# A change to a kernel

A Trainium2 kernel in raw Bass. Each change is traced through the code before it is run; then its result is given, and at the end why.

## The inputs

From the reference program:

~~~python
D_MODEL = 1024
BATCH = 1
SEQ = 512
DEPTH = 1
GRID_W = 64
CTX_LEN = 256
RET_HEADS = 8
RET_QK_DIM = 64
RET_V_DIM = 128
RET_QK_WIDTH = RET_HEADS * RET_QK_DIM
RET_V_WIDTH = RET_HEADS * RET_V_DIM
CHUNK = 128
ROPE_BASE = 10000.0
FOURIER_GROUPS = 4
FOURIER_GROUP_DIM = 128
FOURIER_WIDTH = FOURIER_GROUPS * FOURIER_GROUP_DIM
Q_OFF = 0
K_OFF = Q_OFF + RET_QK_WIDTH
V_OFF = K_OFF + RET_QK_WIDTH
G_OFF = V_OFF + RET_V_WIDTH
F_OFF = G_OFF + RET_V_WIDTH
IN_COLS = F_OFF + FOURIER_WIDTH
N_BRANCHES = 2
FFN_DIM = 2816
CONV_W = 3
N_MOD = 6
EPS = 1e-6
A_GROUPS = 8
A_WIDTH = 1024
A_GROUP_DIM = A_WIDTH // A_GROUPS
N_HEADS = 16
N_KV_HEADS = 4
HEAD_DIM = 64
B_WIDTH = N_HEADS * HEAD_DIM
KV_WIDTH = N_KV_HEADS * HEAD_DIM
WINDOW = 128
BLOCK = 128
N_EXPERTS = 16
CAPACITY_FACTOR = 2
D_EXPERT = 2048
OFF_U = 0
OFF_VA = OFF_U + A_WIDTH
OFF_Q = OFF_VA + A_WIDTH
OFF_K = OFF_Q + B_WIDTH
OFF_VB = OFF_K + KV_WIDTH
OFF_GATE = OFF_VB + KV_WIDTH
_drawn_inputs = setup_inputs
def setup_inputs(seed=0):
    out = dict(first_inputs(seed))
    for name, value in second_inputs(seed + 1).items():
        if name != "x":
            out[name + "_2"] = value
    return out
def setup_inputs(seed=0):
    import zlib
    import numpy as np
    out = dict(_drawn_inputs(seed))
    spreads = {}
    factors = {'b_mod': 4.787,
     'norm1_w': 4.223,
     'b_branch_gate': 8.0,
     'norm2_w': 3.28,
     'conv_b': 8.0,
     'ctx_2': 8.0,
     'c_ctx_2': 6.144,
     'b_ada_2': 5.752,
     'norm1_g_2': 8.0,
     'b_merge_gate_2': 8.0,
     'gmlp_ln_g_2': 8.0,
     'gmlp_ln_b_2': 8.0,
     'b_spatial_2': 8.0,
     'attn_sink_2': 8.0,
     'w_proj_b_2': 3.289,
     'norm2_g_2': 8.0}
    for name, (base, spread) in spreads.items():
        noise = np.random.default_rng([zlib.crc32(name.encode()), seed]).standard_normal(out[name].shape)
        drawn = base * np.exp(spread * noise) if base else spread * noise
        out[name] = __import__('jax').numpy.asarray(drawn.astype(out[name].dtype))
    for name, factor in factors.items():
        out[name] = (out[name] * factor).astype(out[name].dtype)
    return out
~~~

## The kernel

This version passes the check below. Parts that the changes do not touch are left out, as marked.

~~~python
from contextlib import ExitStack
import numpy as np
import concourse.bass as bass
from concourse import mybir
F32 = mybir.dt.float32
F32R = mybir.dt.float32r
ALU = mybir.AluOpType
ACT = mybir.ActivationFunctionType
AX = mybir.AxisListType
P = 128
D = 1024
KT = D // P
L = 512
TT = L // P
LC = 256
CT = LC // P
SLOTS = 6
RAW = 3
HIGH = 3
SLOT = 4096
EPS = 1e-6
H1, DK, DV = 8, 64, 128
FFN = 2816
FT = FFN // P
# ... lines 25 to 31 stand in the diff
PAIRS = NE // 2
FQ = DE // 512
STEPS = 4
PAIR_CHUNKS = 6 * STEPS
# ... lines 36 to 39 left out
CONST = {}
_n = 0
for _name, _w in (("ident", 128), ("swap1", 128), ("swap2", 128), ("mask", 256), ("iota", 64),
                  ("age", 4), ("modsel", 2), ("routesel", NE)):
    CONST[_name] = (_n, _n + _w)
# ... lines 45 to 50 stand in the diff
    def add(self, name, by, width=1):
        if width == 2 and len(self.units) % 2:
            self.units.append(None)
        i = len(self.tiles)
        assert name not in self.where, name
        nth = sum(1 for t in self.tiles if t[1] == by) + 1
        self.tiles.append((name, by, len(self.units), nth, width))
        self.where[name] = i
        self.units += [i] * width
    def bank(self, name):
        return self.tiles[self.where[name]][2] % 8
    def before(self, name):
        _, _, u, _, w = self.tiles[self.where[name]]
        need = {}
        for v in range(u, u + w):
            for back in range(v - 8, -1, -8):
                if self.units[back] is not None:
                    _, by, _, nth, _ = self.tiles[self.units[back]]
# ... lines 69 to 71 left out
def plan_banks():
# ... lines 73 to 171 left out
    rope("q2", 8)
# ... lines 173 to 177 left out
    for t in range(TT):
        b.add(("vb", t), "A")
    for i in range(2):
# ... lines 181 to 194 stand in the diff
    norm("n4")
    b.add("routeT", "A")
    b.add("router", "D")
# ... lines 198 to 209 left out
def build_two_blocks(nc, x, c, ctx, c_ctx, w_mod, b_mod, norm1_w, w_in, ret_decay_f, ret_decay_b,
# ... lines 211 to 218 left out
    with es:
        def sb(name, *shape):
            return es.enter_context(nc.sbuf_tensor(name, [P, *shape], F32))
# ... lines 222 to 225 left out
        slots, slots_r = zip(*(two_types(f"weights{i}", SLOT) for i in range(SLOTS)))
# ... lines 227 to 235 left out
        small = sb("small", 160)
        ps = es.enter_context(nc.psum_tensor("ps", [P, 8 * 512], F32))
        def const(name):
            a, b = CONST[name]
            return cst[:, a:b]
        ident = const("ident")
        eps_col = small[:, 0:1]
        def at(off, *dims, rounded=False):
            n = int(np.prod(dims))
            assert off + n <= AW, (off, n)
            v = (arena_r if rounded else arena)[:, off:off + n]
            if len(dims) == 2:
                v = v.rearrange("p (a b) -> p a b", a=dims[0])
            if len(dims) == 3:
                v = v.rearrange("p (a b c) -> p a b c", a=dims[0], b=dims[1])
            if len(dims) == 4:
                v = v.rearrange("p (a b c d) -> p a b c d", a=dims[0], b=dims[1], c=dims[2])
            return v
        def slot(i, k):
            return slots[i % SLOTS][:, :].rearrange("p (k n) -> p k n", k=k)
        names = """landed0 landed1 landed2 landed3 landed4 landed5 chunk_free tile_full freed_a freed_d consts_in
            vecs_in bcast_in dve_chain pool_chain ones_ready silu_ready mods_ready high_ready low_ready
# ... lines 258 to 265 stand in the diff
        FREED = {"A": S["freed_a"], "D": S["freed_d"]}
        def tile(name):
            w = banks.tiles[banks.where[name]][4]
            k = banks.bank(name)
            return ps[:, k * 512:k * 512 + 512 * w]
        filled = []
        def claim(pe, name):
            for by, count in banks.before(name):
                pe.wait_ge(FREED[by], count)
            return tile(name)
        def fill(name, last):
            assert banks.where[name] == len(filled), name
            filled.append(name)
            last.then_inc(S["tile_full"], 1)
        def wait_full(eng, name):
            eng.wait_ge(S["tile_full"], banks.where[name] + 1)
            return tile(name)
        evacuated = {"A": 0, "D": 0}
        def free(name, by, last):
            _, b, _, nth, _ = banks.tiles[banks.where[name]]
            evacuated[by] += 1
            assert b == by and nth == evacuated[by], name
            if last is None:
                nc.vector.sem_inc(FREED[by], 1)
            else:
                last.then_inc(FREED[by], 1)
        def wait_freed(eng, name):
            _, by, _, nth, _ = banks.tiles[banks.where[name]]
            eng.wait_ge(FREED[by], nth)
# ... lines 295 to 356 left out
        gate_split = split.index(chunk_at["m2", "gate", "a", 0])
        def high_slot(i):
            return HIGH + i % 2
        def next_splits(issued, name):
            n = chunk_at[name]
            ahead = [i for i, m in enumerate(split) if m > n][:1]
            upto = ahead[0] + 1 if ahead and split[ahead[0]] <= n + 2 else len([m for m in split if m <= n])
# ... lines 364 to 453 left out
        q2 = at(4096, KT, L)
        kdup = at(8192, NKV, L)
        krot = at(10240, 2, L)
        rope_cs2 = at(11264, 2, L)
        raw2 = at(12288, 2, L)
# ... lines 459 to 470 stand in the diff
        xe = at(12288, KT, P)
        y_sb = at(13312, D)
        rt_work = at(15360, L)
# ... lines 474 to 476 left out
        aff = at(17408, TT, NE)
# ... lines 478 to 484 left out
        decay = small[:, 8:24]
        sink = small[:, 24:40]
        ea = small[:, 64:80]
# ... lines 488 to 498 stand in the diff
            sp.dma_start(cst[:, :], consts).then_inc(S["consts_in"], 16)
            rows = [
                (0, V1["c"], c), (0, V1["c_ctx"], c_ctx), (0, V1["norm1"], norm1_w), (0, V1["norm2"], norm2_w),
# ... lines 502 to 512 left out
            for k, v in enumerate((ret_decay_f[0], ret_decay_b[0])):
                sp.dma_start(small[:, 8 + 8 * k:16 + 8 * k], v.partition_broadcast(P)).then_inc(S["bcast_in"], 16)
            sp.dma_start(small[:, 24:40], attn_sink_2[0].partition_broadcast(P)).then_inc(S["bcast_in"], 16)
# ... lines 516 to 531 left out
            def load(it, m):
# ... lines 533 to 538 left out
                sp.dma_start(slots[m % SLOTS][:, :], src).then_inc(S[f"landed{m % SLOTS}"], 16)
# ... lines 540 to 556 left out
        def _(pe):
# ... lines 558 to 811 left out
            for cc in range(TT):
                pe.wait_ge(S["ln_ready"], cc + 1)
                for g in range(NG):
                    t = claim(pe, ("mix", g)) if cc == 0 else tile(("mix", g))
                    last = pe.matmul(t[:, cc * P:(cc + 1) * P], va[:, cc, g * P:(g + 1) * P], ws_t[:, g, :],
                                     start=True, stop=True)
                    if cc == TT - 1:
                        fill(("mix", g), last)
            roped("q2", ("in2", 4), 0, 4, "swap2", raw2)
            roped("q2", ("in2", 5), 4, 4, "swap2", raw2, first=lambda: swap("q2", 3, "swap2", raw2))
            swap("q2", 7, "swap2", raw2)
            roped("k2", ("in2", 6), 0, 2, "swap2", raw2)
            swap("k2", 1, "swap2", raw2)
            token_tiles(("in2", 6), [("vb", t) for t in range(TT)], h_parts, c0=256, width=256)
# ... lines 826 to 877 stand in the diff
            pe.wait_ge(S["router_in"], 16)
            r = claim(pe, "routeT")
            for k in range(KT):
# ... lines 881 to 884 left out
            fill("routeT", last)
            r = claim(pe, "router")
# ... lines 887 to 894 left out
            pe.wait_ge(S["aff_ready"], 1)
# ... lines 896 to 899 left out
            pe.wait_ge(S["rank_ready"], 1)
# ... lines 901 to 904 left out
            pe.wait_ge(S["wsel_ready"], TT - 2)
# ... lines 906 to 925 left out
            def widen(it, j, first, full):
                wa, wb = expert_chunk(it, first + 2 * j, 2), expert_chunk(it, first + 2 * j + 1, 2)
                b0 = 0 if first == 0 else 4
# ... lines 929 to 992 left out
        def _(act_e):
# ... lines 994 to 1009 left out
            def norm_affine(m, dst, width, a, shift, high=None, nth=None):
                for k in range(KT + 1):
                    if k < KT:
                        act_e.wait_ge(S["scaled"], KT * m + k + 1)
                        A(dst[:, k, 0:width], dst[:, k, 0:width], ACT.Identity, bias=shift(k), scale=a(k)).then_inc(
# ... lines 1015 to 1017 left out
            def round_h(nth, k, high, src):
                act_e.wait_ge(S["h_plain"], KT * nth + k + 1)
                A(high(k, 0, src.shape[2]), src[:, k, :], ACT.Copy).then_inc(S["h_rounded"], 1)
            issued = [0]
            def prepare(name):
                for i in next_splits(issued, name):
# ... lines 1024 to 1027 left out
                    A(slots_r[high_slot(i)][:, 0:n], slots[sl][:, 0:n], ACT.Copy).then_inc(S["high_ready"], 1)
# ... lines 1029 to 1042 left out
            def branch_highs(tag, p):
                for k in range(branches[tag][p][1]):
                    A((h_high, h_low)[p][:, k, :], branch_views[tag][p][:, k, :], ACT.Copy).then_inc(
                        S["branch_high"], 1)
            def merge_gates(tag, vi):
                for i, (kind, part, nq) in enumerate(MERGE):
                    prepare((tag, kind, part, nq))
                    if kind == "gate":
                        first = 8 if (tag == "m1") == (part == "a") else 0
                        for n in range(4):
                            col = V1["b_gate"] + first + 4 * nq + n
                            copy_out((tag, "gate", part, nq, n), merge_views[tag]["ab".index(part)][:, 4 * nq + n, :],
                                     ACT.Sigmoid, bias=cols[:, vi, col:col + 1])
                    if i == 3:
                        if tag == "m1":
                            wait_freed(act_e, ("z", FG - 1))
                        else:
                            act_e.wait_ge(S["ya_ready"], NG)
                        branch_highs(tag, 0)
                    if i == 4:
# ... lines 1063 to 1069 stand in the diff
                        for k in range(KT):
                            act_e.wait_ge(S["merged_ready"], (0 if tag == "m1" else KT) + k + 1)
                            A(h_high[:, k, :], merge_views[tag][0][:, k, :], ACT.Copy).then_inc(S["merged_high"], 1)
                    if tag == "m1":
# ... lines 1074 to 1095 left out
            A(ea, decay, ACT.Exp).then_inc(S["decay_exp"], 1)
            act_e.wait_ge(S["decay_ready"], 1)
            for d in range(2):
                for t in range(CT):
                    c0 = CONST["age"][0] + 2 * d + t
                    A(ctxw[:, d, t, :], lg[:, 8 * d:8 * d + 8], ACT.Exp, scale=cst[:, c0:c0 + 1]).then_inc(
# ... lines 1102 to 1112 left out
            def decayed_queries(j):
# ... lines 1114 to 1116 left out
                A(qdec[:, 0, :], tpos, ACT.Exp, scale=qcol[:, 0, j:j + 1]).then_inc(S["table_in"], 1)
                A(qdec[:, 1, :], tpos, ACT.Exp, scale=qcol[:, 1, j:j + 1],
                  bias=qcol[:, 2, j:j + 1]).then_inc(S["table_in"], 1)
            def decay_table(h):
                if h >= 2:
                    wait_freed(act_e, ("s", h - 2, TT - 1))
                tb, c0, c1 = table[:, h % 2, :], (TT - 1) * P, TT * P
# ... lines 1124 to 1126 left out
                A(tb[:, c0:c1], tb[:, c0:c1], ACT.Exp).then_inc(S["table_exp"], 1)
# ... lines 1128 to 1170 left out
            def round_act(k):
                act_e.wait_ge(S["act_ready"], k + 1 if k < FT - 2 else FT)
                A(act_high(k), act[:, k, :], ACT.Copy).then_inc(S["act_high"], 1)
            for j in range(UPN):
                prepare(("up", j))
                for n in range(4):
                    f = 2 * j + n % 2 + (FT if n >= 2 else 0)
                    t = wait_full(act_e, ("up", j, n))
                    if j:
                        act_e.wait_ge(S["act_ready"], 2 * (j - 1) + 1 + n % 2)
                    A(conv[:, n, :], t, ACT.Identity, bias=cols[:, 2, 44 + f:45 + f],
                      scale=cols[:, 1, 44 + f:45 + f]).then_inc(S["conv_mid"], 1)
                for n in range(2):
                    wait_freed(act_e, ("up", j, n))
                    A(gelu_a[:, n, :], conv[:, n, :], ACT.Gelu_apprx_tanh).then_inc(S["gelu_ready"], 1)
# ... lines 1186 to 1211 left out
            for hh in range(2):
                prepare(("in2", 2 + hh))
                for t in range(TT):
                    copy_out(("va", hh, t), va[:, t, hh * 512:(hh + 1) * 512], ACT.Gelu_apprx_tanh)
                    if hh:
                        act_e.wait_ge(S["ln_stats"], t + 1)
                        A(stats[:, t, 14:15], stats[:, t, 13:14], ACT.Sqrt, bias=eps_col).then_inc(S["ln_root"], 1)
            for i in range(2):
                copy_out(("ws", i), ws_t[:, 4 * i:4 * i + 4, :].rearrange("p a b -> p (a b)"))
            for i in range(8):
                if i % 4 == 0:
                    prepare(("in2", 4 + i // 4))
                rope_raw("q2", i, 8 + i, raw2, HD ** -0.5)
# ... lines 1225 to 1229 left out
            act_e.wait_ge(S["q_ready"], 18)
            for t in range(TT):
                copy_out(("vb", t), vb[:, t, :], width=256)
# ... lines 1233 to 1261 stand in the diff
                    wait_spent(act_e, split[gate_split - 2])
                    wait_full(act_e, ("vc2", CT - 1))
                c = slice(q * SLOT // 4, (q + 1) * SLOT // 4)
                last = A(slots_r[high_slot(gate_split)][:, c], slots[split[gate_split] % RAW][:, c], ACT.Copy)
# ... lines 1266 to 1287 stand in the diff
                copy_out(("wt", q), wsel_t[:, q, :])
            def keep_gathered(it):
                for hh in range(2):
                    act_e.wait_ge(S["xe_full"], 2 * it + hh + 1)
                    A(xe[:, 4 * hh:4 * hh + 4, :].rearrange("p a b -> p (a b)"),
                      ps[:, (6 + hh) * 512:(7 + hh) * 512], ACT.Copy).then_inc(S["xe_ready"], 1)
            keep_gathered(0)
            for it in range(PAIRS):
                free_before = LOOP_FREE + it * PAIR_CHUNKS
                for n in range(FQ):
# ... lines 1298 to 1301 left out
                    A(hmid[:, n * 512:(n + 1) * 512], ps[:, n * 512:(n + 1) * 512], ACT.Silu).then_inc(
                        S["silu_done"], 1)
                for n in range(FQ):
                    act_e.wait_ge(S["hmt_full"], FQ * it + n + 1)
                    A(hmid_t[:, 4 * n:4 * n + 4, :].rearrange("p a b -> p (a b)"),
                      ps[:, n * 512:(n + 1) * 512], ACT.Copy).then_inc(S["hmt_ready"], 1)
# ... lines 1308 to 1310 left out
                for hh in range(2):
                    A(y_sb[:, hh * 512:(hh + 1) * 512], ps[:, (4 + hh) * 512:(5 + hh) * 512],
                      ACT.Copy).then_inc(S["y_ready"], 1)
# ... lines 1314 to 1318 left out
        def _(ve):
            chained = [0]
            def link(ins):
                chained[0] += 1
                ins.then_inc(S["dve_chain"], 1)
                ve.wait_ge(S["dve_chain"], chained[0])
# ... lines 1325 to 1327 left out
            def prepare(name):
                for i in next_splits(issued, name):
                    sl, n = split[i] % RAW, split_words(i)
                    ve.wait_ge(S["high_ready"], i + 1)
                    ve.tensor_tensor(slots_r[sl][:, 0:n], slots[sl][:, 0:n],
                                     slots_r[high_slot(i)][:, 0:n].bitcast(F32), ALU.subtract).then_inc(
# ... lines 1334 to 1387 left out
                free(name, "D", ve.tensor_tensor(dst.rearrange("p (h e) -> p h e", e=DV), t,
                                                 wide(negmean[:, 4:8].unsqueeze(2), P, 4, DV), ALU.add))
# ... lines 1390 to 1413 left out
                        free(name, "D", ve.tensor_tensor(v, t, v, ALU.mult))
# ... lines 1415 to 1427 left out
                    free(name, "D", ve.scalar_tensor_tensor(xT[:, n, :], t, cc[:, gate + n, 0:1], xT[:, n, :],
                                                            ALU.mult, ALU.add))
# ... lines 1430 to 1487 left out
            free("S", "D", ve.tensor_copy(state[:, :, :, :].rearrange("p d j e -> p (d j e)"), t))
# ... lines 1489 to 1520 left out
            for j in range(UPN):
                prepare(("up", j))
                for n in range(4):
                    f = 2 * j + n % 2 + (FT if n >= 2 else 0)
                    ve.wait_ge(S["conv_mid"], 4 * j + n + 1)
# ... lines 1526 to 1532 left out
                for n in range(2):
                    ve.wait_ge(S["gelu_ready"], 2 * j + n + 1)
                    ve.tensor_tensor(act[:, 2 * j + n, :], gelu_a[:, n, :], conv[:, 2 + n, :],
                                     ALU.mult).then_inc(S["act_ready"], 1)
# ... lines 1537 to 1560 left out
            for t in range(TT):
# ... lines 1562 to 1565 left out
                ve.bn_aggr(stats[:, t, 12:14], stats[:, t, 0:12]).then_inc(S["ln_stats"], 1)
                ve.wait_ge(S["ln_stats"], t + 1)
# ... lines 1568 to 1570 left out
                ve.wait_ge(S["ln_root"], t + 1)
                link(ve.reciprocal(stats[:, t, 14:15], stats[:, t, 14:15]))
                ve.scalar_tensor_tensor(va[:, t, :], va[:, t, :], stats[:, t, 14:15], ln_rows[:, 1, :],
                                        ALU.mult, ALU.add).then_inc(S["ln_ready"], 1)
            for g in range(NG):
                t = wait_full(ve, ("mix", g)).rearrange("p (c q) -> p c q", q=P)
                if g >= 2:
                    ve.wait_ge(S["ya_ready"], g - 1)
# ... lines 1579 to 1581 left out
            ve.wait_ge(S["ya_ready"], NG)
            for i in range(8):
                if i % 4 == 0:
                    prepare(("in2", 4 + i // 4))
                rope_sum("q2", i, 8 + i, rope_cs2, rsin2, rcos2, q2[:, i, :])
# ... lines 1587 to 1589 left out
                rope_sum("k2", i, 16 + i, rope_cs2, rsin2, rcos2, krot[:, i, :])
            ve.wait_ge(S["q_ready"], 18)
            for kv in range(NKV):
                for o in (0, 64):
# ... lines 1594 to 1599 stand in the diff
                    for o in (0, 64):
# ... lines 1601 to 1637 stand in the diff
                c = slice(q * SLOT // 4, (q + 1) * SLOT // 4)
                last = ve.tensor_tensor(slots_r[sl][:, c], slots[sl][:, c],
                                        slots_r[high_slot(gate_split)][:, c].bitcast(F32), ALU.subtract)
# ... lines 1641 to 1656 stand in the diff
            r = wait_full(ve, "router")[:, 0:TT * NE].rearrange("p (t e) -> p t e", e=NE)
            top = rt_small[:, 0:TT]
# ... lines 1659 to 1668 stand in the diff
                S["aff_ready"], 1)
            free("affT", "D", ve.tensor_copy(aff_t[0:NE, :], wait_full(ve, "affT")[0:NE, :]))
            wait_freed(ve, "affT")
            src = aff_t[0:NE, :]
            for i in range(CAP // 8):
                link(ve.max(top8[0:NE, :], src))
                link(ve.match_replace(out=rt_work[0:NE, :], in_to_replace=top8[0:NE, :], in_values=src,
                                      imm_value=-1.0))
                src = rt_work[0:NE, :]
            link(ve.tensor_tensor(chosen[0:NE, :], rt_work[0:NE, :], aff_t[0:NE, :], ALU.not_equal))
            link(ve.tensor_tensor_scan(rank[0:NE, :], chosen[0:NE, :], chosen[0:NE, :], 0.0, ALU.add, ALU.bypass))
            link(ve.tensor_tensor(rank[0:NE, :], rank[0:NE, :], chosen[0:NE, :], ALU.mult))
            ve.tensor_scalar(rank[0:NE, :], rank[0:NE, :], -1.0, None, ALU.add).then_inc(S["rank_ready"], 1)
# ... lines 1682 to 1689 left out
            ve.wait_ge(S["sel_ready"], TT)
            for t in range(2, TT):
                ve.tensor_tensor(wsel[:, t, :].rearrange("p (e j) -> p e j", e=NE),
                                 sel[:, t, :].rearrange("p (e j) -> p e j", e=NE),
                                 wide(aff[:, t, :].unsqueeze(2), P, NE, CAP), ALU.mult).then_inc(
                                     S["wsel_ready"], 1)
            for q in range(1, PAIRS, 2):
                free(("wt", q), "D", ve.tensor_copy(wsel_t[:, q, :], wait_full(ve, ("wt", q))))
            def add_scattered(it, b0):
                for d in range(KT):
                    ve.wait_ge(S["sc_full"], KT * it + d + 1)
                    b = b0 + d % 4
                    ve.scalar_tensor_tensor(xT[:, d, :], ps[:, b * 512:(b + 1) * 512],
                                            mod_cols2[:, 40 + d, 0:1], xT[:, d, :],
                                            ALU.mult, ALU.add).then_inc(S["x_added"], 1)
            for it in range(PAIRS):
                if it:
                    add_scattered(it - 1, 4)
                for n in range(FQ):
# ... lines 1709 to 1713 left out
                    ve.tensor_tensor(hmid[:, n * 512:(n + 1) * 512], hmid[:, n * 512:(n + 1) * 512],
                                     ps[:, (4 + n) * 512:(5 + n) * 512], ALU.mult).then_inc(S["hm_ready"], 1)
            add_scattered(PAIRS - 1, 0)
            for k in range(KT):
                w = cols[:, 3, V1["final"] + k:V1["final"] + k + 1]
                ve.wait_ge(S["x_added"], KT * (PAIRS - 1) + k + 1)
                ve.tensor_scalar(hT[:, k, :], xT[:, k, :], w, None, ALU.mult).then_inc(S["scaled"], 1)
            wait_freed(ve, "nf2")
            wait_full(ve, ("n4", "wide"))
            ve.reciprocal(recip[:, 0:TT], root[:, 0:TT]).then_inc(S["recip_ready"], 1)
            ve.wait_ge(S["recip_ready"], len(norm_tags))
            for t in range(TT):
                free(("ot", t, 1), "D", ve.tensor_scalar(out_sb[:, t, 512:1024], wait_full(ve, ("ot", t, 1)),
                                                         recip[:, t:t + 1], None, ALU.mult))
        @block.gpsimd
        def _(po):
# ... lines 1730 to 1733 left out
            def rope_cosines(tag, i, g, cs, rawbuf, rcosbuf):
# ... lines 1735 to 1737 left out
                po.tensor_tensor(rcosbuf[:, i % 2, :], rawbuf[:, i % 2, :], cs[:, 0, :], ALU.mult).then_inc(
# ... lines 1739 to 1749 left out
            def table_argument(h):
                if h >= 2:
                    wait_freed(po, ("s", h - 2, TT - 1))
                c0, c1 = (TT - 1) * P, TT * P
# ... lines 1754 to 1789 left out
                        po.tensor_tensor(a[:, k, :], a[:, k, :], b[:, k, :], ALU.add).then_inc(S["merged_ready"], 1)
# ... lines 1791 to 1824 left out
def shape_constants():
# ... lines 1826 to 1842 left out
    mask = np.zeros((P, 2, P), f)
# ... lines 1844 to 1891 left out
~~~

## The check

Each version is built for the chip and then run in the instruction-level simulator with its race detector on. The run must end, and the outputs must be finite and agree with the reference within bounds. A version can fail by a data race, a semaphore race, a deadlock, NaN or inf, wrong values, a read of memory that it has not written, or a refusal by the build. The simulator fills memory that was never written with NaN and refuses most reads of bytes that still belong to an earlier tile.

## Change 1, to the kernel above

~~~diff
--- before.py
+++ after.py
@@ -25,7 +25,7 @@
 UPN = FFN // 256
 FG = 4
 NH, NKV, HD = 16, 4, 64
-LAG = 2
+UNITS = NKV * TT
 NG = 8
 AW = 18100
 NE, DE, CAP = 16, 2048, 64
@@ -45,6 +45,16 @@
     _n += _w
 NCONST = _n
 MERGE = [(kind, part, nq) for kind in ("gate", "proj") for part in "ab" for nq in range(2)]
+def window(i):
+    n = i % TT
+    b0, b1 = max(n - 1, 0), min(n + 2, TT)
+    return i // TT, n, b0, b1, b1 - b0 + CT
+def masked(n):
+    return [(0, 0)] * (n > 0) + [(min(n, 1) + 1, 1)] * (n < TT - 1)
+ACT_TURNS = 3
+def turns_before(i, by):
+    return sum(min(window(j)[4], ACT_TURNS) if by == "A" else max(window(j)[4] - ACT_TURNS, 0)
+               for j in range(i))
 class Banks:
     def __init__(self):
         self.tiles, self.where, self.units = [], {}, []
@@ -181,14 +191,6 @@
         b.add(("kc2", i), "D")
     for t in range(CT):
         b.add(("vc2", t), "A")
-    for i in range(NH * TT + LAG):
-        if i < NH * TT:
-            b.add(("as", i), "A", 2)
-        if i >= LAG:
-            if (i - LAG) % 4 == 1 and i > LAG + 1:
-                b.add(("pv", (i - LAG) // 4 - 1), "D")
-            b.add(("at", i - LAG), "A", 2)
-    b.add(("pv", NH * TT // 4 - 1), "D")
     merge("m2")
     for n in range(KT):
         b.add(("out2", n), "D")
@@ -258,8 +260,9 @@
             loads_turn wsel_half merged_high merged_low branch_high branch_low act_high act_low h_plain
             h_rounded h4_ready sq_ready recip_ready scaled h_ready rope_cos rope_in q_ready kw_ready
             decay_ready qdec_ready dist_in table_in table_arg table_exp table_ready o_square g_ready
-            merged_ready conv_mid gelu_ready act_ready ln_ready ln_stats ln_root ya_ready row_max exp_done
-            p_scaled sink_exp kdup_ready router_in aff_ready rank_ready sel_ready wsel_ready
+            merged_ready conv_mid gelu_ready act_ready ln_ready ln_stats ln_root ya_ready exp_done
+            kdup_ready mask_ready as_half as_full nm_ready sink_arg sink_exp at_full at_kept_a at_kept_d
+            r_ready pv_full pv_free row_ready aff_exp router_in aff_ready rank_ready sel_ready wsel_ready
             xe_full xe_ready gate_full up_full silu_done hm_ready hmt_full hmt_ready y_ready sc_full x_added
             stored decay_exp stage2_in""".split()
         S = {n: es.enter_context(nc.semaphore(n)) for n in names}
@@ -459,12 +462,15 @@
         rcos2 = at(13312, 2, L)
         rsin2 = at(16384, 2, L)
         vb = at(11264, TT, NKV * HD)
-        kcdup = at(12288, NKV, LC)
-        vcx = at(10240, CT, NKV * HD)
-        NPB = 3
-        prob2 = at(13312, NPB, 640)
-        prob_ts = [at(15232, 5, 4, P), slots[high_slot(gate_split - 1)][:, 0:5 * 4 * P].rearrange(
-            "p (a b c) -> p a b c", a=5, b=4)]
+        kcdup = at(10240, NKV, LC)
+        vcx = at(12288, CT, NKV * HD)
+        spare, spare_r = slots[high_slot(gate_split - 1)], slots_r[high_slot(gate_split - 1)]
+        PW = 5 * P
+        probs2 = [at(15360 + PW * j, PW) for j in range(4)] + [spare[:, 4 * PW + PW * j:5 * PW + PW * j]
+                                                               for j in range(2)]
+        prob_ts = [at(12800, 4 * PW), spare[:, 0:4 * PW]]
+        mask_r = spare_r[:, 6 * PW:6 * PW + 2 * P].rearrange("p (m s) -> p m s", m=2)
+        ident_r = at(17920, P, rounded=True)
         h2_tok = at(0, TT, D)
         sel = at(4096, TT, D)
         wsel_t = at(8192, PAIRS, L)
@@ -488,11 +494,11 @@
         lg = small[:, 80:96]
         qcol = small[:, 96:108].rearrange("p (a b) -> p a b", a=3)
         ctxw = small[:, 112:144].rearrange("p (d t h) -> p d t h", d=2, t=CT)
-        neg_m = small[:, 144:148]
-        den = small[:, 148:152]
-        sink_e = small[:, 152:156]
+        nsink = small[:, 64:80]
+        neg_m, den, sink_e, rden, sink_t = (small[:, 80 + 8 * j:88 + 8 * j].rearrange("p (b r) -> p b r", b=2)
+                                            for j in range(5))
+        tops = small[:, 120:124].rearrange("p (b g) -> p b g", b=2)
         negmean = at(17536, 8)
-        row_top = at(17792, 4)
         block = es.enter_context(nc.Block())
         @block.sync
         def _(sp):
@@ -826,52 +832,97 @@
             pe.wait_ge(S["h_ready"], 5 * KT)
             feature_tiles(("in2", 6), [("kc2", i) for i in range(2)], hc2_parts, width=LC)
             token_tiles(("in2", 6), [("vc2", t) for t in range(CT)], hc2_parts, c0=256, width=256)
-            def item(i):
-                kv, n, r = i // 16, (i // 4) % 4, i % 4
-                return kv, n, r, max(n - 1, 0), min(n + 2, TT)
-            def att_scores(i):
-                kv, n, r, b0, b1 = item(i)
-                h = 4 * kv + r
-                o = 64 * (h % 2)
-                t = claim(pe, ("as", i))
-                lq = q2[o:o + 64, h // 2, n * P:(n + 1) * P]
-                pe.matmul(t[:, 512 - (b1 - b0) * P:512], lq, kdup[o:o + 64, kv, b0 * P:b1 * P],
-                          start=True, stop=True)
-                fill(("as", i), pe.matmul(t[:, 512:512 + LC], lq, kcdup[o:o + 64, kv, :],
-                                          start=True, stop=True))
-            def att_turn(i):
-                _, _, _, b0, b1 = item(i)
-                pe.wait_ge(S["p_scaled"], i + 1)
-                t = claim(pe, ("at", i))
-                nb = b1 - b0 + CT
-                o = (3 - (b1 - b0)) * P
+            def att_scores(i, p):
+                kv, n, b0, b1, nb = window(i)
+                w = (b1 - b0) * P
+                if i:
+                    pe.wait_ge(S["exp_done"], 4 * (i - 1) + 2 * p + 2)
+                heads = [(64 * g, 3 * 512 * p + g * nb * P) for g in range(2)]
+                for o, c in heads:
+                    local = pe.matmul(ps[:, c:c + w], q2[o:o + 64, 2 * kv + p, n * P:(n + 1) * P],
+                                      kdup[o:o + 64, kv, b0 * P:b1 * P], start=True, stop=False)
+                local.then_inc(S["as_half"], 1)
+                for o, c in heads:
+                    if len(masked(n)) == 2:
+                        t = ps[:, c:c + w].rearrange("p (b s) -> p b s", s=P)[:, 0:3:2, :]
+                        pe.matmul(t, ident_r, mask_r, start=False, stop=True)
+                    else:
+                        (b, m), = masked(n)
+                        pe.matmul(ps[:, c + b * P:c + b * P + P], ident_r, mask_r[:, m, :],
+                                  start=False, stop=True)
+                for j in range(2):
+                    for o, c in heads:
+                        whole = (c + w) // 512 == (c + w + P) // 512
+                        if whole and j:
+                            continue
+                        if j:
+                            pe.wait_ge(S["as_half"], 2 * i + p + 1)
+                        k0, k1 = j * P, LC if whole else (j + 1) * P
+                        last = pe.matmul(ps[:, c + w + k0:c + w + k1], q2[o:o + 64, 2 * kv + p, n * P:(n + 1) * P],
+                                         kcdup[o:o + 64, kv, k0:k1], start=True, stop=True)
+                        if k1 == LC:
+                            last.then_inc(S["as_full"], 1)
+            def att_turn(i, u):
+                nb = window(i)[4]
+                if u >= nb:
+                    return
+                pe.wait_ge(S["exp_done"], 4 * i + (4 * u + 3) // nb + 1)
+                if u >= 2 and u - 2 < ACT_TURNS:
+                    pe.wait_ge(S["at_kept_a"], turns_before(i, "A") + u - 1)
+                elif u >= 2:
+                    pe.wait_ge(S["at_kept_d"], turns_before(i, "D") + u - 1 - ACT_TURNS)
+                elif u == 0 and i:
+                    pe.wait_ge(S["at_kept_a"], turns_before(i, "A"))
+                    pe.wait_ge(S["at_kept_d"], turns_before(i, "D"))
+                elif u == 1 and i >= 2:
+                    pe.wait_ge(S["pv_free"], i - 1)
+                t = ps[:, (6 + u % 2) * 512:(7 + u % 2) * 512]
+                for x in range(4):
+                    r, b = divmod(4 * u + x, nb)
+                    last = pe.transpose(t[:, x * P:(x + 1) * P],
+                                        probs2[(4 * i + r) % 6][:, b * P:(b + 1) * P], ident)
+                last.then_inc(S["at_full"], 1)
+            def att_values(i):
+                kv, n, b0, b1, nb = window(i)
+                pe.wait_ge(S["at_kept_a"], turns_before(i + 1, "A"))
+                pe.wait_ge(S["at_kept_d"], turns_before(i + 1, "D"))
+                if i + 1 < UNITS:
+                    pe.wait_ge(S["at_kept_d"], turns_before(i + 1, "D") + 1)
+                t = ps[:, 7 * 512:8 * 512]
+                pt = prob_ts[i % 2][:, 0:4 * nb * P].rearrange("p (a g b q) -> p g b a q", a=2, g=2, b=nb)
                 for b in range(nb):
-                    last = pe.transpose(t[:, b * P:(b + 1) * P],
-                                        prob2[:, i % NPB, o + b * P:o + (b + 1) * P], ident)
-                fill(("at", i), last)
-            def att_values(g):
-                kv, n, _, b0, b1 = item(4 * g)
-                wait_freed(pe, ("at", 4 * g + 3))
-                t = claim(pe, ("pv", g))
-                nb = b1 - b0 + CT
-                for b in range(nb):
-                    vals = (vb[:, b0 + b, :] if b < b1 - b0 else vcx[:, b - (b1 - b0), :])
-                    for par in range(2):
-                        last = pe.matmul(t[64 * par:64 * par + 64, 0:256].rearrange("p (a q) -> p a q", a=2),
-                                         vals[:, kv * HD:(kv + 1) * HD], prob_ts[g % 2][:, b, par:4:2, :],
-                                         start=(b == 0), stop=(b == nb - 1))
-                fill(("pv", g), last)
+                    vals = vb[:, b0 + b, :] if b < b1 - b0 else vcx[:, b - (b1 - b0), :]
+                    for g in range(2):
+                        pe.matmul(t[64 * g:64 * g + 64, 0:256].rearrange("p (a q) -> p a q", a=2),
+                                  vals[:, kv * HD:(kv + 1) * HD], pt[:, g, b, :, :],
+                                  start=(b == 0), stop=(b == nb - 1))
+                pe.wait_ge(S["r_ready"], i + 1)
+                for a in range(2):
+                    for g in range(2):
+                        r = 2 * a + g
+                        last = pe.matmul(t[64 * g:64 * g + 64, 256 + a * P:256 + (a + 1) * P],
+                                         rden[:, i % 2, r:r + 1].broadcast_to([P, 64]), ident,
+                                         start=True, stop=True)
+                        if a == 1:
+                            last.then_inc(S["pv_full"], 1)
             pe.wait_ge(S["kdup_ready"], 1)
+            pe.wait_ge(S["mask_ready"], 2)
             wait_freed(pe, ("kc2", 1))
             wait_freed(pe, ("vc2", CT - 1))
-            for i in range(NH * TT + LAG):
-                if i < NH * TT:
-                    att_scores(i)
-                if i >= LAG:
-                    if (i - LAG) % 4 == 1 and i > LAG + 1:
-                        att_values((i - LAG) // 4 - 1)
-                    att_turn(i - LAG)
-            att_values(NH * TT // 4 - 1)
+            for i in range(UNITS + 2):
+                if i < UNITS:
+                    att_scores(i, 0)
+                if 0 < i <= UNITS:
+                    att_turn(i - 1, 0)
+                    att_turn(i - 1, 1)
+                if i < UNITS:
+                    att_scores(i, 1)
+                if 0 < i <= UNITS:
+                    for u in range(2, 5):
+                        att_turn(i - 1, u)
+                if i >= 2:
+                    att_values(i - 2)
+            pe.wait_ge(S["pv_free"], UNITS)
             merge("m2")
             out_proj("out2", "m2", 6, "n4")
             norm(6, "n4", L, k0=6)
@@ -1063,7 +1114,7 @@
                         if tag == "m1":
                             act_e.wait_ge(S["g_ready"], KT)
                         else:
-                            wait_freed(act_e, ("pv", NH * TT // 4 - 1))
+                            act_e.wait_ge(S["pv_free"], UNITS)
                         branch_highs(tag, 1)
                     if i == 7:
                         wait_full(act_e, (tag, "proj", "a", 1, 3))
@@ -1233,29 +1284,32 @@
             act_e.wait_ge(S["kdup_ready"], 1)
             for t in range(CT):
                 copy_out(("vc2", t), vcx[:, t, :], width=256)
-            def widths(i):
-                n = (i // 4) % 4
-                return (2 if n in (0, 3) else 3) * P
-            def att_exp(i):
-                h = 4 * (i // 16) + i % 4
-                w = widths(i)
-                act_e.wait_ge(S["row_max"], i + 1)
-                t = tile(("as", i))
-                if i >= NPB:
-                    wait_full(act_e, ("at", i - NPB))
-                if i >= 4:
-                    act_e.wait_ge(S["p_scaled"], i - 3)
-                free(("as", i), "A", A(prob2[:, i % NPB, 384 - w:640], t[:, 512 - w:768], ACT.Exp,
-                                       bias=neg_m[:, i % 4:i % 4 + 1], accum_out=den[:, i % 4:i % 4 + 1]))
-                A(sink_e[:, i % 4:i % 4 + 1], sink[:, h:h + 1], ACT.Exp,
-                  bias=neg_m[:, i % 4:i % 4 + 1]).then_inc(S["sink_exp"], 1)
-            def att_keep(i):
-                nb = widths(i) // P + CT
-                if i % 4 == 0 and i >= 8:
-                    wait_full(act_e, ("pv", i // 4 - 2))
-                t = wait_full(act_e, ("at", i))
-                free(("at", i), "A", A(prob_ts[i // 4 % 2][:, 0:nb, i % 4, :],
-                                       t[:, 0:nb * P].rearrange("p (b q) -> p b q", b=nb), ACT.Copy))
+            A(ident_r, ident, ACT.Copy).then_inc(S["mask_ready"], 1)
+            A(mask_r, const("mask").rearrange("p (m s) -> p m s", m=2), ACT.Copy).then_inc(S["mask_ready"], 1)
+            def att_exp(i, p):
+                kv, n, _, _, nb = window(i)
+                act_e.wait_ge(S["nm_ready"], 2 * i + p + 1)
+                for g in range(2):
+                    r = 2 * p + g
+                    c = 3 * 512 * p + g * nb * P
+                    j = 4 * i + r
+                    if j >= 6:
+                        before, rb = divmod(j - 6, 4)
+                        nbb = window(before)[4]
+                        upto = (rb * nbb + nbb - 1) // 4 + 1
+                        act_e.wait_ge(S["at_full"], sum(window(x)[4] for x in range(before)) + upto)
+                    if i >= 2:
+                        act_e.wait_ge(S["r_ready"], i - 1)
+                    A(probs2[j % 6][:, 0:nb * P], ps[:, c:c + nb * P], ACT.Exp,
+                      bias=neg_m[:, i % 2, r:r + 1], accum_out=den[:, i % 2, r:r + 1]).then_inc(S["exp_done"], 1)
+            def att_sink(i):
+                act_e.wait_ge(S["sink_arg"], i + 1)
+                act_e.wait_ge(S["exp_done"], 4 * i + 4)
+                A(sink_e[:, i % 2, :], sink_t[:, i % 2, :], ACT.Exp).then_inc(S["sink_exp"], 1)
+            def att_keep(i, u):
+                act_e.wait_ge(S["at_full"], sum(window(x)[4] for x in range(i)) + u + 1)
+                A(prob_ts[i % 2][:, 512 * u:512 * u + 512], ps[:, (6 + u % 2) * 512:(7 + u % 2) * 512],
+                  ACT.Copy).then_inc(S["at_kept_a"], 1)
             def gate_high(q):
                 if q == 0:
                     landed(act_e, order[split[gate_split]])
@@ -1266,22 +1320,25 @@
                 if q == 3:
                     last.then_inc(S["high_ready"], 1)
             issued[0] = gate_split + 1
-            for i in range(NH * TT + LAG):
+            for i in range(UNITS + 1):
+                if i:
+                    for u in range(ACT_TURNS):
+                        att_keep(i - 1, u)
+                if i < UNITS:
+                    att_exp(i, 0)
+                    att_exp(i, 1)
+                    att_sink(i)
                 if 2 <= i < 6:
                     gate_high(i - 2)
-                if i < NH * TT:
-                    att_exp(i)
-                if i >= LAG:
-                    att_keep(i - LAG)
-            wait_full(act_e, ("pv", NH * TT // 4 - 1))
+            act_e.wait_ge(S["pv_full"], 2 * UNITS)
             merge_gates("m2", 3)
             for nq in range(2):
                 prepare(("out2", nq))
             norm_squares(6, "n4", xT, L, lambda k: wait_freed(act_e, ("out2", k)))
             norm_affine(6, hT, L, lambda k: scale_a[:, 2, k:k + 1], lambda k: mod_cols2[:, 24 + k, 0:1])
             copy_out("routeT", rt_work)
-            act_e.wait_ge(S["row_max"], NH * TT + 1)
-            A(aff[:, :, :], aff[:, :, :], ACT.Exp).then_inc(S["exp_done"], 1)
+            act_e.wait_ge(S["row_ready"], 1)
+            A(aff[:, :, :], aff[:, :, :], ACT.Exp).then_inc(S["aff_exp"], 1)
             for t in range(TT):
                 copy_out(("ht", t, 0), h2_tok[:, t, 0:512])
             for q in range(0, PAIRS, 2):
@@ -1594,6 +1651,7 @@
                     last = ve.tensor_copy(kdup[o:o + 64, kv, :],
                                           krot[64 * (kv % 2):64 * (kv % 2) + 64, kv // 2, :])
             last.then_inc(S["kdup_ready"], 1)
+            ve.wait_ge(S["kdup_ready"], 1)
             for i in range(2):
                 t = wait_full(ve, ("kc2", i))
                 for kv in (2 * i, 2 * i + 1):
@@ -1601,37 +1659,40 @@
                         last = ve.tensor_copy(kcdup[o:o + 64, kv, :],
                                               t[64 * (kv % 2):64 * (kv % 2) + 64, 0:LC])
                 free(("kc2", i), "D", last)
-            mask_rows = const("mask").rearrange("p (m s) -> p m s", m=2)
-            def att_max(i):
-                n, h = (i // 4) % 4, 4 * (i // 16) + i % 4
-                w = (2 if n in (0, 3) else 3) * P
-                t = wait_full(ve, ("as", i))
-                if n == 0:
-                    v, m = t[:, 384:512], mask_rows[:, 1, :]
-                elif n == 3:
-                    v, m = t[:, 256:384], mask_rows[:, 0, :]
-                else:
-                    v, m = t[:, 128:512].rearrange("p (b s) -> p b s", s=P)[:, 0:3:2, :], mask_rows
-                link(ve.tensor_tensor(v, v, m, ALU.add))
-                link(ve.tensor_reduce(row_top[:, 0:1], t[:, 512 - w:768], AX.X, ALU.max))
-                if i >= 4:
-                    ve.wait_ge(S["sink_exp"], i - 3)
-                ve.tensor_scalar(neg_m[:, i % 4:i % 4 + 1], row_top[:, 0:1], sink[:, h:h + 1], -1.0,
-                                 ALU.max, ALU.mult).then_inc(S["row_max"], 1)
-            def att_scale(i):
-                n = (i // 4) % 4
-                w = (2 if n in (0, 3) else 3) * P
-                c0 = i % 4
+            link(ve.tensor_scalar(nsink, sink, -1.0, None, ALU.mult))
+            def att_max(i, p):
+                kv, _, _, _, nb = window(i)
+                c, h = 3 * 512 * p, 4 * kv + 2 * p
+                ve.wait_ge(S["as_full"], 4 * i + 2 * p + 2)
+                link(ve.tensor_reduce(tops[:, p, :],
+                                      ps[:, c:c + 2 * nb * P].rearrange("p (g s) -> p g s", g=2), AX.X, ALU.max))
+                if i >= 2:
+                    ve.wait_ge(S["sink_exp"], i - 1)
+                ve.scalar_tensor_tensor(neg_m[:, i % 2, 2 * p:2 * p + 2], tops[:, p, :], -1.0, nsink[:, h:h + 2],
+                                        ALU.mult, ALU.min).then_inc(S["nm_ready"], 1)
+                if p:
+                    ve.wait_ge(S["nm_ready"], 2 * i + 2)
+                    ve.tensor_tensor(sink_t[:, i % 2, :], neg_m[:, i % 2, :], sink[:, 4 * kv:4 * kv + 4],
+                                     ALU.add).then_inc(S["sink_arg"], 1)
+            def att_recip(i):
                 ve.wait_ge(S["sink_exp"], i + 1)
-                link(ve.tensor_tensor(row_top[:, 1:2], den[:, c0:c0 + 1], sink_e[:, c0:c0 + 1], ALU.add))
-                link(ve.reciprocal(row_top[:, 2:3], row_top[:, 1:2]))
-                p = prob2[:, i % NPB, 384 - w:640]
-                ve.tensor_scalar(p, p, row_top[:, 2:3], None, ALU.mult).then_inc(S["p_scaled"], 1)
-            def att_out(g):
-                kv, n = g // 4, g % 4
-                t = wait_full(ve, ("pv", g))
-                free(("pv", g), "D", ve.tensor_copy(q2[:, 2 * kv:2 * kv + 2, n * P:(n + 1) * P],
-                                                    t[:, 0:256].rearrange("p (a q) -> p a q", a=2)))
+                if i >= 2:
+                    ve.wait_ge(S["pv_full"], 2 * (i - 1))
+                link(ve.tensor_tensor(rden[:, i % 2, :], den[:, i % 2, :], sink_e[:, i % 2, :], ALU.add))
+                ve.reciprocal(rden[:, i % 2, :], rden[:, i % 2, :]).then_inc(S["r_ready"], 1)
+            def att_keep(i, u):
+                if u >= window(i)[4]:
+                    return
+                ve.wait_ge(S["at_full"], sum(window(x)[4] for x in range(i)) + u + 1)
+                ve.tensor_copy(prob_ts[i % 2][:, 512 * u:512 * u + 512],
+                               ps[:, (6 + u % 2) * 512:(7 + u % 2) * 512]).then_inc(S["at_kept_d"], 1)
+            def att_out(i):
+                kv, n = window(i)[:2]
+                t = ps[:, 7 * 512:8 * 512].rearrange("p (m a q) -> p m a q", m=2, a=2)
+                v = q2[:, 2 * kv:2 * kv + 2, n * P:(n + 1) * P]
+                ve.wait_ge(S["pv_full"], 2 * (i + 1))
+                link(ve.tensor_copy(v, t[:, 0, :, :]))
+                ve.tensor_tensor(v, v, t[:, 1, :, :], ALU.mult).then_inc(S["pv_free"], 1)
             def gate_low(q):
                 sl = split[gate_split] % RAW
                 ve.wait_ge(S["high_ready"], gate_split + 1)
@@ -1641,16 +1702,21 @@
                 if q == 3:
                     last.then_inc(S["low_ready"], 1)
             issued[0] = gate_split + 1
-            for i in range(NH * TT + LAG):
-                if 7 <= i < 11:
-                    gate_low(i - 7)
-                if i < NH * TT:
-                    att_max(i)
-                if 0 < i <= NH * TT:
-                    att_scale(i - 1)
-                if (i - LAG) % 4 == 2 and i > LAG + 2:
-                    att_out((i - LAG) // 4 - 1)
-            att_out(NH * TT // 4 - 1)
+            for i in range(UNITS + 2):
+                if 0 < i <= UNITS:
+                    att_recip(i - 1)
+                if i < UNITS:
+                    att_max(i, 0)
+                if 0 < i <= UNITS:
+                    att_keep(i - 1, 3)
+                if i < UNITS:
+                    att_max(i, 1)
+                if 0 < i <= UNITS:
+                    att_keep(i - 1, 4)
+                if i >= 2:
+                    att_out(i - 2)
+                if 6 <= i < 10:
+                    gate_low(i - 6)
             merged_tiles("m2")
             projected("out2", mod_cols2)
             norm_scale(6, "n4", xT, hT, L)
@@ -1659,10 +1725,10 @@
             link(ve.tensor_reduce(top, r, AX.X, ALU.max))
             free("router", "D", ve.tensor_tensor(aff, r, wide(top.unsqueeze(2), P, TT, NE), ALU.subtract))
             wait_freed(ve, "router")
-            ve.sem_inc(S["row_max"], 1)
+            ve.sem_inc(S["row_ready"], 1)
             for t in range(TT):
                 free(("ht", t, 1), "D", ve.tensor_copy(h2_tok[:, t, 512:1024], wait_full(ve, ("ht", t, 1))))
-            ve.wait_ge(S["exp_done"], 1)
+            ve.wait_ge(S["aff_exp"], 1)
             link(ve.tensor_reduce(rt_small[:, 4:8], aff, AX.X, ALU.add))
             link(ve.reciprocal(rt_small[:, 4:8], rt_small[:, 4:8]))
             ve.tensor_tensor(aff, aff, wide(rt_small[:, 4:8].unsqueeze(2), P, TT, NE), ALU.mult).then_inc(
~~~

### Trace

1. The diff, in order.
 - `LAG` goes and `UNITS = 16` comes; `window`, `masked`, `ACT_TURNS = 3` and `turns_before` are new.
 - The bank plan loses every `as`, `at` and `pv` tile. Attention now addresses `ps` directly: scores in banks 0-5, transposes in banks 6 and 7, values in bank 7.
 - The semaphore list drops `row_max` and `p_scaled` and gains `as_half`, `as_full`, `nm_ready`, `at_full`, `at_kept_a`, `at_kept_d`, `r_ready`, `pv_full`, `pv_free` and others.
 - The arena moves: `kcdup` 10240, `vcx` 12288, `probs2` 15360 plus the spare slot, `prob_ts` 12800 plus spare, `mask_r` in spare, `ident_r` 17920. In `small`, columns 64-124 are reused.
 - PE, ACT and DVE attention code is rewritten. The merge gate waits on `pv_free`, and the router uses `row_ready` and `aff_exp`.

2. Windows. n = 0..3 gives nb = 4, 5, 5, 4. `masked` gives [(1,1)], [(0,0),(2,1)], the same again, then [(0,0)]. The removed code masked the second local block at n=0, the first at n=3, and blocks 0 and 2 between. These agree.

3. Memory. `probs2` takes 15360..17920 in the arena and 2560..3840 in spare. `prob_ts` takes 12800..15360 and spare 0..2560. `mask_r` ends at 3840+256 = 4096 = `SLOT`. `ident_r` ends at 18048, below `AW` = 18100. The buffers hidden near 17600-17900 are left out and not judged. Does `kcdup` at 10240 destroy `krot`? The same engine reads `krot` for `kdup`, then runs the added `ve.wait_ge(S["kdup_ready"], 1)`, so the reads are finished. `vcx` over `raw2` is written after ACT waits on `kdup_ready`, which follows all rope sums. In `small`, five 8-wide groups fill 80..120 and `tops` fills 120..124, with no overlap.

4. Entry to banks 0-7. Scores for unit 0 have no claim. The last eight planned tiles are four `vb`, two `kc2` and two `vc2`, one per bank. `wait_freed` on ("kc2",1) and ("vc2",1) covers all D and A frees before them, so every bank is empty.

5. Scores, nb=5, p=0. Head 0 occupies columns 0..640 and head 1 occupies 640..1280. Local products lie in 0..384 (bank 0) and 640..1024 (bank 1). The context for head 0 splits into 384..512 and 512..640; for head 1 it is whole at 1024..1280, bank 2. Do two row tiles write bank 1 together? Head 1's local product uses rows 64-127 and head 0's second context block uses rows 0-63. The wait on `as_half` at 2i+p+1 is met by the last local matmul, so they are separated. The Trainium skill's PSUM page makes a starting matmul clear the bits, not the data, of the whole bank. Each context start comes after the mask accumulations in its bank, so no addition is lost. With nb=4, heads 0 and 1 keep to banks 0 and 1.

6. Mask product. `ident_r.T @ mask_r` puts mask[q,s] at row q, as the former addition did. The mask constants are left out, so their magnitude is not judged. PE waits for `mask_ready` 2, which is both rounded copies.

7. Counts. `as_full` rises by 2 per pair, matching 4i+2p+2. `exp_done` rises by 4 per unit. Score overwrite waits 4(i-1)+2p+2, the two exps of the same pair; each exp follows `nm_ready`, hence the maximum. Banks 0-5 are safe. `den` reuse waits `r_ready` i-1, the reciprocal of unit i-2. Probability slot j%6 waits for the transposes of j-6: for i=2, r=0, j-6=2 is unit 0 row 2, `upto`=3, correct for nb=4.

8. Transposes. u=2 waits for A's keep of u=0, u=3 for u=1, and u=4 for A's third keep. u=0 waits for every keep of the previous unit. For i≥2, u=1 waits `pv_free` i-1, meaning unit i-2's output has left bank 7.

9. Does the schedule cycle? At loop trip 5 PE issues scores(5,0), turns 0-1 of unit 4, scores(5,1), turns 2-3, then values(3). DVE runs recip(4), max(5,0), keep(4,3), max(5,1), out(3). ACT keeps three turns, then runs exps for 5. values(3) needs keep(4,3), which DVE reaches after scores(5,0). No cycle appears.

10. Can a keep overwrite `prob_ts[i%2]` while values(i-2) read it? turn(i,0) is issued after values(i-2), and the TensorE page says matmuls complete in program order, so `at_full` implies those reads finished.

11. Bank 7, middle trip. values(3) is followed by turn(5,0), then turn(5,1) with `pv_free` ≥ 4, so att_out(3) has read bank 7. Then values(4) comes at the end of that trip. Consecutive values calls are therefore separated through the u=1 turn between them.

12. Bank 7, last trips. Trip 16: no scores; turn(15,1) waits `pv_free` ≥ 14, i.e. unit 13; turns 2 and 3 follow; then `att_values(14)`, bringing `pv_full` to 30. Trip 17: `0 < i <= UNITS` is false, so no turn runs. `att_values(15)` is next. Its waits are `at_kept_a` ≥ `turns_before(16,"A")` = 48 and `at_kept_d` ≥ `turns_before(16,"D")` = 24. The `i + 1 < UNITS` branch is skipped.

13. Do those waits imply att_out(14)? D keeps: (1+2+2+1)·4 = 24, the last being keep(15,3). In DVE trip 16 that keep precedes `att_out(14)`. values(14) itself already waited for `turns_before(15,"D") + 1` = 24. A's 48 are keeps of unit 15, independent of att_out(14). The later `r_ready` ≥ 16 comes from recip(15), at the start of DVE trip 16, again earlier. `pe.wait_ge(S["pv_free"], UNITS)` stands only after the loop.

14. So after values(14), PE may start `t[64*g:..., 0:256]` of unit 15 with `start=True`. Meanwhile att_out(14) waits `pv_full` ≥ 30 and only then reads `t[:, 0, :, :]` and `t[:, 1, :, :]` of bank 7. The read of unit 14 and the write of unit 15 cover the same columns and quadrants, unordered. The PSUM page also calls a TensorE write beside a VectorE read in one bank and quadrant a collision.

15. Remaining places. att_out has an SBUF and a PSUM input, and `link` orders its in-place product. Recip(15) waits `pv_full` 28, so `rden[1]` of unit 13 is finished. `row_ready` and `aff_exp` pair one to one. The merge claims follow the final `pv_free` wait.

16. Weighing: bookkeeping, masks, rows and arena reuse close on printed lines. One order is missing: att_out(14)'s reads of bank 7 against values(15). No schedule supplies it, and PE goes on immediately while DVE only then begins two dependent reads. The forecast is a data race on PSUM bank 7 near the end of attention; wrong values for unit 14 would be its consequence.

Verdict before the run: it fails with a data race (chance of passing: 5 in 100).

### Result

The version failed with a data race.

~~~text
PsumBankConflict: PSUM bank conflict (core 0): DVE READ(ps) and the earlier PE WRITE(ps) both use PSUM bank 7, partitions 0-31, and nothing orders them: the earlier instruction is PE instruction #5527 and engine DVE is only synchronized with PE instructions through #5526.
Prior Instruction I-7080 :  PE Matmult wait:S[at_kept_d]>=24 out=[dt.float32@ps_set+3584:[[4096, 64], [1, 256]]] in=[dt.float32@weights3_set:[[4096, 128], [1024, 2], [1, 128]], dt.float32@arena_set+11968:[[18100, 128], [1, 64]]] start_tensor_calc=True stop_tensor_calc=False tile_size=(128, 64) tile_position=(0, 0) 
Current Instruction I-14015 : DVE TensorCopy wait:S[pv_full]>=30 out=[dt.float32@arena_set+7424:[[18100, 128], [512, 2], [1, 128]]] in=[dt.float32@ps_set+3584:[[4096, 128], [1, 256]]]  update:S[dve_chain]++1
~~~

## Trying a fix

Steps 12 to 14 found it: PE #5527 is `att_values(15)` after `at_kept_d` 24, and I-14015 is `att_out(14)` reading bank 7 after `pv_full` 30. `att_values(i)` itself must wait for `pv_free` i, which covers the last unit without a turn.

~~~diff
--- before.py
+++ after.py
@@ -889,4 +889,6 @@
                 if i + 1 < UNITS:
                     pe.wait_ge(S["at_kept_d"], turns_before(i + 1, "D") + 1)
+                if i:
+                    pe.wait_ge(S["pv_free"], i)
                 t = ps[:, 7 * 512:8 * 512]
                 pt = prob_ts[i % 2][:, 0:4 * nb * P].rearrange("p (a g b q) -> p g b a q", a=2, g=2, b=nb)
~~~

`pv_free` 15 comes from the product in `att_out(14)`, which follows its linked copy, so both reads of bank 7 precede `att_values(15)`. For units 1 to 14 the wait in `att_turn(i + 1, 1)` already asked for the same count. No cycle arises: `att_out(14)` needs only `att_values(14)`. The remaining risk is a fault after attention or a wrong value that the race hid; the printed merge and router counts agree. Chance of passing: 90 in 100.

The patched version passed the check.

The run confirms that the added wait removes the fault in the simulator; the patched version was not run on a chip. It cures the race. For units 1 to 14 the turn's wait already asked for `pv_free` i, so only unit 15 gains order, and only its overlap with `att_out(14)` is given up. The forecast's "needs only `att_values(14)`" is too narrow: DVE's queued work comes first, none of it waiting for `att_values(15)`.

## Why change 1 failed

Two value products in bank 7 need the earlier unit's output between them, and here that order sat in the `u == 1` turn, which the drain trip skips, and in the `at_kept_d` wait under `i + 1 < UNITS`, which unit 15 skips. Before the change each `("pv", g)` tile was claimed through the bank plan, which waits for the freeing of the bank's earlier tile.

A chip would be exposed too. The Trainium skill's PSUM page says a TensorE write beside a VectorE read of one bank and quadrant raises `PSUM_COLLISION`, mostly with wrong read data.

The trace in hindsight. Steps 12 to 14 decided the fault and hold. Step 3 set aside the left-out arena buffers and step 6 the left-out mask constants. The patched version's pass settles those two doubts for the simulator only, along with the entry to banks 0-7 in step 4 and the possible cycle in step 9. The trace named no second fault, and the run showed none.

To carry over. When a hand-written pipeline replaces planned bank claims and reuse of a PSUM bank is ordered by a wait inside a neighbouring stage, run the drain trips in which that stage is skipped, and check that the last writer still waits for the previous reader.
